# A change to a kernel

A Trainium2 kernel in raw Bass for eight cores. Each change is traced through the code before it is run; then its result is given, and at the end why.

## The inputs

From the reference program:

~~~python
D_MODEL = 1024
BATCH = 1
SEQ = 2048
DEPTH = 1
N_MEM = 256
GLA_HEADS = 4
GLA_DK = D_MODEL // 16
GLA_DV = D_MODEL // 8
GLA_RANK = 16
GLA_GATE_NORM = 16.0
GLA_CHUNK = 64
SB_HEADS = 4
SB_DH = D_MODEL // 16
SB_BLOCK = 128
SB_GROUPS = 8
MEM_HEADS = 4
MEM_DH = D_MODEL // 16
GLA_QK_W = GLA_HEADS * GLA_DK
GLA_V_W = GLA_HEADS * GLA_DV
SB_W = SB_HEADS * SB_DH
MEM_W = MEM_HEADS * MEM_DH
D_MIX = GLA_V_W + SB_W + MEM_W
SPLIT_NAMES = ("gla_q", "gla_k", "gla_v", "gla_gate", "gla_alpha",
               "sb_q", "sb_k", "sb_v", "sb_gate", "mem_q", "mem_gate")
SPLIT_SIZES = (GLA_QK_W, GLA_QK_W, GLA_V_W, GLA_V_W, GLA_RANK,
               SB_W, SB_W, SB_W, SB_W, MEM_W, MEM_W)
D_IN = 3088
ALPHA = (2.0 * DEPTH) ** 0.25
BETA = (8.0 * DEPTH) ** -0.25
LN_EPS = 1e-5
RMS_EPS = 1e-6
kernel_name = "gla_stickbreaking_memxattn_deepnorm_hybrid"
_drawn_inputs = setup_inputs
def setup_inputs(seed: int = 0) -> dict:
    key = jax.random.key(seed)
    ks = jax.random.split(key, 10)
    x = jax.random.normal(ks[0], (BATCH, SEQ, D_MODEL), jnp.float32)
    mem = jax.random.normal(ks[1], (BATCH, N_MEM, D_MODEL), jnp.float32)
    col_scale = np.full((D_IN,), D_MODEL ** -0.5, np.float32)
    off = 0
    for name, n in zip(SPLIT_NAMES, SPLIT_SIZES):
        if name in ("gla_v", "sb_v"):
            col_scale[off:off + n] *= BETA
        off += n
    w_in = jax.random.normal(ks[2], (DEPTH, D_MODEL, D_IN), jnp.float32) * jnp.asarray(col_scale)
    w_alpha2 = jax.random.normal(ks[3], (DEPTH, GLA_RANK, GLA_QK_W), jnp.float32) * GLA_RANK ** -0.5
    b_alpha = 0.1 * jax.random.normal(ks[4], (DEPTH, GLA_QK_W), jnp.float32)
    gla_norm_w = 1.0 + 0.02 * jax.random.normal(ks[5], (DEPTH, GLA_DV), jnp.float32)
    mkv_scale = np.concatenate([np.full((MEM_W,), D_MODEL ** -0.5, np.float32),
                                np.full((MEM_W,), D_MODEL ** -0.5 * BETA, np.float32)])
    w_mem_kv = jax.random.normal(ks[6], (DEPTH, D_MODEL, 2 * MEM_W), jnp.float32) * jnp.asarray(mkv_scale)
    w_out = jax.random.normal(ks[7], (DEPTH, D_MIX, D_MODEL), jnp.float32) * (D_MIX ** -0.5 * BETA)
    ln_g = 1.0 + 0.02 * jax.random.normal(ks[8], (DEPTH, D_MODEL), jnp.float32)
    ln_b = 0.02 * jax.random.normal(ks[9], (DEPTH, D_MODEL), jnp.float32)
    return {"x": x, "mem": mem, "w_in": w_in, "w_alpha2": w_alpha2, "b_alpha": b_alpha,
            "gla_norm_w": gla_norm_w, "w_mem_kv": w_mem_kv, "w_out": w_out,
            "ln_g": ln_g, "ln_b": ln_b}
def setup_inputs(seed=0):
    import zlib
    import numpy as np
    out = dict(_drawn_inputs(seed))
    spreads = {}
    factors = {'mem': 6.657,
     'b_alpha': 6.255,
     'gla_norm_w': 43.02,
     'w_mem_kv': 5.744,
     'ln_g': 8.984,
     'ln_b': 8.555}
    for name, (base, spread) in spreads.items():
        noise = np.random.default_rng([zlib.crc32(name.encode()), seed]).standard_normal(out[name].shape)
        drawn = base * np.exp(spread * noise) if base else spread * noise
        out[name] = __import__('jax').numpy.asarray(drawn.astype(out[name].dtype))
    for name, factor in factors.items():
        out[name] = (out[name] * factor).astype(out[name].dtype)
    return out
~~~

## The kernel

This version passes the check below. Parts that the changes do not touch are left out, as marked.

~~~python
import concourse.bass as bass
from concourse import mybir
from concourse.alu_op_type import AluOpType as ALU
from contextlib import ExitStack
F32 = mybir.dt.float32
F32R = mybir.dt.float32r
I32 = mybir.dt.int32
AX = mybir.AxisListType
ACT = mybir.ActivationFunctionType
CORES = 8
P = 128
T = 2048
D = 1024
KC = D // P
OWN = T // CORES
TILES = OWN // P
NPAIR = T // OWN
NPRE = NPAIR - 1
BANK = 512
N_MEM = 256
GLA_H, DK, DV, RANK = 4, 64, 128, 16
SB_H, DH = 4, 64
# ... lines 23 to 26 left out
HW = SB_H * DH
SCALE = DH ** -0.5
# ... lines 29 to 52 left out
def project_own(nc, ins, ident, later, ones, x_hi, x_lo, x_raw, wk, wvka, q_both, gate, gv, qs, att, kd, end_decay, mem_out, o_sb, state, scratch, units_ps, k_ps):
# ... lines 54 to 57 left out
    unit_at = {name: n for n, name in enumerate(UNITS)}
    item_at = {name: n for n, name in enumerate(ITEMS)}
# ... lines 60 to 63 left out
    dram |= {name: ins["w_own"][n] for n, name in enumerate(D_COLS)}
    dram |= {f"gq{n}": dram["gq"][:, n * D:(n + 1) * D] for n in range(2)}
    dram |= {"gv0": ins["w_gv"][0]} | {f"wvka{n}": ins["w_vka"][n] for n in range(2)}
    LOADS = ["x", "gk", "gq", *ITEMS[ITEMS.index("mq"):]]
    RS = 3
    NB = 2
    with ExitStack() as ctx:
        sb = lambda n, s, d=F32: ctx.enter_context(nc.sbuf_tensor(n, s, d))
        sem = lambda n: ctx.enter_context(nc.semaphore(n))
# ... lines 73 to 83 left out
        logit, soft = o_sb[:, 0:PAIRS, :], o_sb[:, PAIRS:2 * PAIRS, :]
# ... lines 85 to 93 left out
        bank = ctx.enter_context(nc.psum_tensor("own_bank", [P, 5, BANK], F32))
# ... lines 95 to 120 left out
        def act_count(name):
            return BY_ACT.index(name) + 1
        def taken(name):
            if name in TAKEN_BY_ACT:
                return evacuated_act, TAKEN_BY_ACT.index(name) + 1
            return evacuated, TAKEN_BY_DVE.index(name) + 1
        def flat(x):
            return x.rearrange("p k t -> p (k t)")
        def places(name):
# ... lines 130 to 134 left out
            n = "ab".index(at[1])
# ... lines 136 to 140 left out
        def parts(name):
# ... lines 142 to 144 left out
            if name[:-1] in PIECES:
                unit_, n = name[:-1], int(name[-1])
                size = 2 * D // PIECES[unit_]
                raw = quarter_raw(n)[:, D // 2:] if unit_ == "gk" else raw_of(LOADS.index(unit_))[:, n * size:(n + 1) * size]
                return [raw, *(words[:, n * size:(n + 1) * size] for words in places(unit_))]
            raw = raw_of(LOADS.index(name))
# ... lines 151 to 160 left out
        def x_quarter(q, *xs):
            ks = slice(q * KC // XQ, (q + 1) * KC // XQ)
# ... lines 163 to 170 left out
        def head_rows(h):
            return slice(h % 2 * DK, h % 2 * DK + DK)
        @block.sync
        def _(sp):
# ... lines 175 to 180 left out
            for n, name in list(enumerate(LOADS))[RS:]:
# ... lines 182 to 190 left out
        def _(pool):
            nc.gpsimd.memset(places("ga")[0][:, 0:KC * P].bitcast(F32), 0.0).then_inc(pads_set, 1)
            pool.wait_ge(pads_set, 1)
            for pad in mq_pad:
                for half in range(2):
                    rows = slice((1 - half) * DH, (2 - half) * DH)
                    nc.gpsimd.memset(pad[rows, half::2, :].bitcast(F32), 0.0).then_inc(pads_set, 1)
# ... lines 198 to 208 left out
            for l, c in enumerate(LEVELS):
                for n, (base, sign) in enumerate(((0, 1), (c - 1, -1))):
# ... lines 211 to 220 left out
        def _(act):
            load_table(nc, EXP_LN_SET)
            def round_item(name):
# ... lines 224 to 230 left out
                else:
                    n = LOADS.index("gq" if name == "gq1" else name)
# ... lines 233 to 237 left out
                raw, hi, _ = parts(name)
                nc.scalar.activation(hi, raw, ACT.Copy).then_inc(rounded, 1)
            def take(name):
                act.wait_ge(acc_ready, unit_at[name] + 1)
                acc = of_unit(name)
                if name in TAKEN_BY_ACT:
                    if name == "vm":
                        last = nc.scalar.activation(vm, acc, ACT.Copy)
                    elif name == "gv0":
                        last = nc.scalar.activation(gv[:, :, 0:2 * P], acc, ACT.Copy)
                    else:
                        for a in range(2):
                            last = nc.scalar.activation(qk[:, :, W + a * P:W + (a + 1) * P],
                                                        acc[:, a, :].rearrange("p (s t) -> p s t", t=P), ACT.Copy)
                    last.then_inc(evacuated_act, 1)
                    return
                if name == "km":
                    last = nc.scalar.activation(km[0], acc, ACT.Copy)
                else:
                    to = q_both if name == "sq" else mq_pad[0]
                    for half in range(2):
                        rows = slice(half * DH, (half + 1) * DH)
                        last = nc.scalar.activation(to[rows, half::2, :], acc[rows], ACT.Copy)
# ... lines 261 to 269 left out
            def take_g(s):
                act.wait_ge(summed, PAIRS * (s + 1))
                nc.scalar.activation(fac[:, s, FROM_START, :].rearrange("p (a t) -> p a t", t=P),
                                     gsum[:, :, s * P:(s + 1) * P], ACT.Copy, scale=1.0 / GATE_NORM).then_inc(g_copied, 1)
# ... lines 274 to 285 left out
            def copy_probs(s):
# ... lines 287 to 289 left out
                nc.scalar.activation(probsT[:, :, :].rearrange("p (b j) t -> p b j t", b=2),
                                     wide_ps.rearrange("p b (j t) -> p b j t", t=P), ACT.Copy
                                     ).then_inc(pt_done, 1)
            def spread_queries(s):
# ... lines 294 to 298 left out
                for l, c in enumerate(LEVELS):
                    for half in range(2):
                        rows = slice(half * DK, (half + 1) * DK)
                        last = nc.scalar.activation(
                            spread[rows, l, :, half, :].rearrange("p a (b r) -> p a b r", r=c),
                            fac[rows, s, l, :].rearrange("p (a b u r) -> p a b u r", a=PAIRS, u=2, r=c)[:, :, :, 1, :], ACT.Copy)
                    if l % 2 or l == NL - 1:
                        last.then_inc(spread_done, 1)
            for q in range(XQ):
                act.wait_ge(x_loaded[q], 16)
                (hi,), raw = x_quarter(q, x_hi)
                nc.scalar.activation(hi, raw, ACT.Copy).then_inc(x_rounded, 1)
# ... lines 311 to 338 left out
            nc.scalar.activation(kd[:, :], kd_ps, ACT.Copy).then_inc(natural, 1)
# ... lines 340 to 346 left out
        def _(dve):
# ... lines 348 to 351 left out
            def take(name):
# ... lines 353 to 357 left out
                if name in ("sq", "mq"):
                    hi, lo = (q_both, q_both) if name == "sq" else mq_pad
                    for half in range(2):
                        rows = slice(half * DH, (half + 1) * DH)
                        to = slice((1 - half) * DH, (2 - half) * DH) if name == "sq" else rows
                        last = nc.vector.tensor_tensor(lo[to, half::2, :], acc[rows], hi[rows, half::2, :].bitcast(F32),
# ... lines 364 to 379 left out
            def take_memory(s):
# ... lines 381 to 384 left out
                nc.vector.tensor_tensor(mem_out[:, s, :].rearrange("p (h d) -> p h d", d=DH),
                                        mo_ps[:, s, :].rearrange("p (h d) -> p h d", d=DH),
                                        inverse[:, s, :].rearrange("p (h a) -> p h a", a=1).to_broadcast([P, MEM_H, DH]),
# ... lines 388 to 391 left out
            def multiply(s):
                dve.wait_ge(fac_done, s + 1)
                dve.wait_ge(*taken("gq"))
                for l, c in enumerate(LEVELS):
# ... lines 396 to 434 left out
            for a in range(PAIRS):
                last = nc.vector.tensor_scalar(logit[:, a, :], logit_ps[:, a * OWN:(a + 1) * OWN], b2[:, a:a + 1], None, ALU.add)
# ... lines 437 to 443 left out
            for s in range(TILES):
                for a in range(PAIRS):
                    cols = slice(s * P, (s + 1) * P)
                    nc.vector.tensor_tensor_scan(gsum[:, a, cols], unit[:, :], soft[:, a, cols], 0.0, ALU.mult, ALU.add
# ... lines 448 to 473 left out
        def _(pe):
            def run(name, between=(), later_on=()):
# ... lines 476 to 491 left out
                elif name == "gk":
                    for q in range(XQ):
                        pe.wait_ge(x_split, q + 1)
                        pe.wait_ge(*split_done(f"gk{q}"))
                        for a, n in ((a, n) for a in range(2) for n in range(KC // XQ)):
                            k, at_ = q * KC // XQ + n, (q * 2 + a) * KC // XQ + n
                            ws = (w[:, at_ * P:(at_ + 1) * P] for w in (whi, wlo))
                            for i, (w, x) in enumerate(three_passes(*ws, x_hi[:, at, k], x_lo[:, at, k])):
                                last = nc.tensor.matmul(acc[:, a * OWN:(a + 1) * OWN], w, x, start=(k == 0 and a == 0 and i == 0),
                                                        stop=(k == KC - 1 and a == 1 and i == 2), skip_group_check=True)
                elif name in ("vm", "gv0", "sv"):
                    for i in range(2):
# ... lines 504 to 506 left out
                        for k in range(KC):
# ... lines 508 to 511 left out
                            for n, (w, x) in enumerate(three_passes(*ws, x_hi[:, at, k], x_lo[:, at, k])):
                                last = nc.tensor.matmul(acc[:, i * 2 * P:(i + 1) * 2 * P], x[:, i * P:(i + 1) * P], w,
                                                        start=(k == 0 and n == 0), stop=(k == KC - 1 and n == 2))
                else:
                    for a in range(2):
# ... lines 517 to 521 left out
                        for k in range(KC):
# ... lines 523 to 526 left out
                            for n, (w, x) in enumerate(three_passes(*ws, x_hi[:, at, k], x_lo[:, at, k])):
# ... lines 528 to 537 left out
            def scores(s):
# ... lines 539 to 541 left out
                for h in range(MEM_H):
                    out_ = wide_ps[:, h // 2, h % 2 * N_MEM:(h % 2 + 1) * N_MEM]
                    q = [m[:, h, s * P:(s + 1) * P] for m in mq_pad]
                    for n, (a, b) in enumerate(three_passes(*q, km[0][:, h // 2, :], km[1][:, h // 2, :])):
# ... lines 546 to 554 left out
            def memory_output(s):
# ... lines 556 to 558 left out
                for j in range(MEM_H * MB):
                    h, b = j // MB, j % MB
                    last = nc.tensor.matmul(mo_ps[:, s, h * DH:(h + 1) * DH], probsT[:, j, :], vm[:, b, h * DH:(h + 1) * DH],
                                            start=(b == 0), stop=(b == MB - 1))
                last.then_inc(mo_ready, 1)
            def level_bank(s, b):
                pe.wait_ge(spread_done, 4 * s + b + 1)
                if 4 * s + b >= 2:
                    before, of = divmod(4 * s + b - 2, 4)
                    pe.wait_ge(overlaid, before * (NL + 1) + min(2 * of + 2, NL))
                for l in range(2 * b, min(2 * b + 2, NL)):
                    for a in range(PAIRS):
                        at = (l % 2) * W + a * P
                        last = nc.tensor.matmul(lev_ps(b)[:, at:at + P], fac[:, s, l, a * P:(a + 1) * P],
                                                spread[:, l, a, :, :].rearrange("p h r -> p (h r)"), start=True, stop=True)
                last.then_inc(lev_ready, 1)
            def keys_queries(s):
                if s:
                    pe.wait_ge(overlaid, s * (NL + 1))
                for odd in range(2):
                    if odd:
                        pe.wait_ge(even_done, s + 1)
                    for h in range(odd, GLA_H, 2):
                        rows, a = head_rows(h), h // 2
                        last = nc.tensor.matmul(kq_ps[:, h * P:(h + 1) * P], qk[rows, s, a * P:(a + 1) * P],
                                                qk[rows, s, W + a * P:W + (a + 1) * P], start=True, stop=True)
                    last.then_inc(kq_ready if odd else even_done, 1)
            def turn_keys():
                pe.wait_ge(made, 5)
                pe.wait_ge(m_done, 1)
                for a in range(PAIRS):
                    last = nc.tensor.transpose(kd_ps[:, a * P:(a + 1) * P], fac[:, 0, TO_END, a * P:(a + 1) * P], ident[:])
                last.then_inc(turned, 1)
            run("gk")
            run("ga")
            run("gq", [logits])
            run("mq")
            run("sq")
            run("gv0")
            run("km")
            run("vm")
            run("sv", [lambda: scores(0)])
            level_bank(0, 0)
            level_bank(0, 1)
            turn_probs(0)
            keys_queries(0)
            turn_keys()
            scores(1)
            level_bank(0, 2)
            level_bank(0, 3)
            level_bank(1, 0)
            level_bank(1, 1)
            memory_output(0)
            run("sk", [lambda: level_bank(1, 2), lambda: level_bank(1, 3)], [lambda: turn_probs(1), lambda: keys_queries(1)])
            memory_output(1)
def stick_prefix(nc, ins, x_hi, x_lo, x_raw, wk, wvka, q_both, v_ps, kt_ps, ident, k_all, ga_all, o_sb, gate, w2_raw, w2, low_0, k_ps):
    NUNIT = NPAIR * SB_H
    SIG, PROD = 2, 3
    RS = 2
# ... lines 618 to 623 stand in the diff
        ps = lambda n, s: ctx.enter_context(nc.psum_tensor(n, s, F32))
        sem = lambda n: ctx.enter_context(nc.semaphore(n))
        k_both, k_lo = (sb(n, [P, 2, SB_H, OWN], F32R) for n in ("k_both", "k_lo"))
        v_both = sb("v_both", [P, 2, 2, SB_H, 2, DH], F32R)
        beta = sb("beta", [P, SIG, TILES, OWN])
        keep = sb("keep", [P, SIG, TILES, OWN])
        prod = sb("prod", [P, PROD, TILES, OWN + 1])
        carry = sb("carry", [P, SB_H, TILES])
        wT = [sb(f"wT_{part}", [P, 2, 2, TILES, P], F32R) for part in ("hi", "lo")]
        zs, tb, ob = ps("zs", [P, 2, BANK]), ps("tb", [P, BANK]), ps("ob", [P, SB_H, OWN])
        loaded = [sem(f"pre_loaded{s}") for s in range(RS)]
        gw_rounded, gw_split, gate_ready, gate_sig, gate_taken = (sem(n) for n in (
            "gw_rounded", "gw_split", "gate_ready", "gate_sig", "gate_taken"))
        x_rounded, x_split = sem("pre_x_rounded"), sem("pre_x_split")
        kt_ready, kt_rounded, kt_taken = sem("kt_ready"), sem("kt_rounded"), sem("kt_taken")
        k_copied, k_padded = sem("k_copied"), sem("k_padded")
        v_ready, v_rounded, v_taken = sem("v_ready"), sem("v_rounded"), sem("v_taken")
        k_ready, k_taken = sem("k_ready"), sem("k_taken")
        z_ready, sig_done, masked = sem("z_ready"), sem("sig_done"), sem("masked")
        scanned, carried, w_done, w_turned = sem("scanned"), sem("carried"), sem("w_done"), sem("w_turned")
        wt_rounded, wt_done, av_done, o_moved = sem("wt_rounded"), sem("wt_done"), sem("av_done"), sem("o_moved")
        w2_loaded, w2_rounded, w2_split = sem("w2_loaded"), sem("w2_rounded"), sem("w2_split")
        low_set, low_turned, low_rounded, low_done = (sem(n) for n in (
            "low_0_set", "low_0_turned", "low_0_rounded", "low_0_done"))
        block = ctx.enter_context(nc.Block())
        HEAD_ROWS = [(slice(half * DH, (half + 1) * DH), slice(half, None, 2)) for half in range(2)]
        QUARTERS = SB_H
        def near_x():
            raw = x_raw[:, (NPRE + NG + 1) % RS, 0:2 * D].rearrange("p (i d) -> p i d", d=D)
            return raw, x_hi[:, 0].rearrange("p k t -> p (k t)").rearrange("p (i d) -> p i d", d=D)
        def load_done(n):
            return loaded[n % RS], (n // RS + (n % RS > 0)) * 16
        def quarter(j, h):
            ks = slice(h * KC // QUARTERS, (h + 1) * KC // QUARTERS)
            raw = x_raw[:, (j - 1) % RS, 0:2 * D].rearrange("p (k t) -> p k t", t=OWN)
            return raw[:, ks], x_hi[:, j % 2, ks], x_lo[:, j % 2, ks]
        def gate_weights(g):
            raw = x_raw[:, (NPRE + g) % RS, 0:2 * D]
            if g == 0:
                return raw, *(x[:, (LAST - 1) % 2].rearrange("p k t -> p (k t)") for x in (x_hi, x_lo))
            if g in (1, V1):
                return raw, *(w[:, :, :, :].rearrange("p a k c -> p (a k c)") for w in wk)
            flat = (w[:, :, :].rearrange("p k c -> p (k c)") for w in wvka)
            return raw, *(w[:, (g - 2) * 2 * D:(g - 1) * 2 * D] for w in flat)
        def gate_bank(g):
            return (kt_ps, v_ps)[g % 2][:, :].rearrange("p (a s t) -> p a s t", a=2, s=TILES)
        def gate_view(g):
            return gate[:, :, 2 * g:2 * g + 2, :].rearrange("p s a t -> p a s t")
        @block.sync
        def _(sp):
            for n in range(1, NPRE + NG + 2):
                if RS < n < NPRE + RS:
                    sp.wait_ge(x_split, QUARTERS * (n - RS))
                elif n >= NPRE + RS:
                    sp.wait_ge(gw_split, n - NPRE - RS + 1)
                if n < NPRE:
                    src = ins["xT"][n].rearrange("p k t -> p (k t)")
                elif n < NPRE + NG:
                    src = ins["w_gate"][n - NPRE]
# ... lines 683 to 689 left out
            sp.wait_ge(*load_done(NPRE + NG + 1))
        @block.gpsimd
        def _(pool):
            for (_, heads), (others, _) in zip(HEAD_ROWS, HEAD_ROWS[::-1]):
                nc.gpsimd.memset(k_lo[others, :, heads, :].bitcast(F32), 0.0).then_inc(k_padded, 1)
            pool.wait_ge(k_padded, 2)
            nc.gpsimd.memset(low_0[:, :].bitcast(F32), 1.0).then_inc(low_set, 1)
            for n in range(SB_H):
                pool.wait_ge(sig_done, n + 1)
                for t in range(TILES):
                    for buf, fill in ((beta, 0.0), (keep, 1.0)):
                        part = buf[:, n % SIG, t, :]
                        last = nc.gpsimd.affine_select(out=part, in_=part, compare_op=ALU.is_gt, fill=fill, base=t * P,
                                                       pattern=[[-1, OWN]], channel_multiplier=1)
                last.then_inc(masked, 1)
            pool.wait_ge(low_set, 1)
        @block.scalar
        def _(act):
            def round_x(j, h):
                act.wait_ge(*load_done(j - 1))
                if j > 2:
                    act.wait_ge(k_ready, 2 * (j - 2))
                raw, hi, _ = quarter(j, h)
                nc.scalar.activation(hi, raw, ACT.Copy).then_inc(x_rounded, 1)
            def sigmoids(n):
                act.wait_ge(z_ready, n + 1)
                if n >= SIG:
                    act.wait_ge(w_done, n - SIG + 1)
                s = n % SIG
                z = zs[:, n % 2, :].rearrange("p (t k) -> p t k", t=TILES)
                nc.scalar.activation(beta[:, s], z, ACT.Sigmoid, scale=SCALE)
                nc.scalar.activation(keep[:, s], z, ACT.Sigmoid, scale=-SCALE).then_inc(sig_done, 1)
            def round_keys(j):
                if j:
                    act.wait_ge(kt_ready, j)
                if j >= 2:
                    act.wait_ge(z_ready, SB_H * (j - 1))
                for rows, heads in HEAD_ROWS:
                    last = nc.scalar.activation(k_both[rows, j % 2, heads, :], kt_ps[rows, :].rearrange("p (a t) -> p a t", a=2), ACT.Copy)
                last.then_inc(kt_rounded, 1)
            def round_values(j):
                if j:
                    act.wait_ge(v_ready, j)
                if j >= 2:
                    act.wait_ge(av_done, SB_H * (j - 1))
                nc.scalar.activation(v_both[:, j % 2, :, :, 0, :], v_ps[:, :].rearrange("p (i h d) -> p i h d", i=2, d=DH),
                                     ACT.Copy).then_inc(v_rounded, 1)
            def take_gla(j, i):
                act.wait_ge(k_ready, 2 * (j - 1) + i + 1)
                nc.scalar.activation(k_all[:, j - 1, i, :], k_ps[:, 0:HW], ACT.Copy)
                nc.scalar.activation(ga_all[:, j - 1, i, :], k_ps[:, HW:HW + RANK], ACT.Copy).then_inc(k_taken, 1)
            def round_wT(n):
                act.wait_ge(w_turned, n + 1)
                if n >= 2:
                    act.wait_ge(av_done, n - 1)
                nc.scalar.activation(wT[0][:, n % 2], tb[:, :].rearrange("p (i t q) -> p i t q", i=2, t=TILES), ACT.Copy
                                     ).then_inc(wt_rounded, 1)
            def round_gate_weights(g):
                n = NPRE + g
                act.wait_ge(*load_done(n))
                act.wait_ge(*((k_ready, 2 * (NPRE - 1)), (kt_ready, NPRE), (k_ready, 2 * NPRE), (k_ready, 2 * NPRE),
                              (gate_ready, 2))[g])
# ... lines 752 to 759 stand in the diff
                    last = nc.scalar.activation(gate_view(g)[:, a], gate_bank(g)[:, a], ACT.Sigmoid)
                last.then_inc(gate_sig, 1)
            round_keys(0)
            sigmoids(0)
            round_values(0)
            sigmoids(1)
            for n in range(NUNIT):
                j, h = divmod(n, SB_H)
                if n + 2 < NUNIT:
                    sigmoids(n + 2)
                if h == 0 and j >= 1:
                    take_gla(j, 1)
                if h == 1 and j + 1 < NPAIR:
                    round_keys(j + 1)
                if h == 2 and j + 1 < NPAIR:
                    take_gla(j + 1, 0)
                if j == LAST and 0 < h < NG:
                    gate_sigmoid(h - 1)
                if n == NUNIT - 1:
                    act.wait_ge(*load_done(NPRE + NG + 1))
                    act.wait_ge(gate_ready, 1)
# ... lines 781 to 786 stand in the diff
                    act.wait_ge(w2_loaded, 16)
                    nc.scalar.activation(w2[:, :], w2_raw[:, :], ACT.Copy).then_inc(w2_rounded, 1)
                if (j, h) == (LAST, 1):
                    act.wait_ge(low_set, 1)
                    act.wait_ge(low_turned, 1)
                    for rows in (slice(0, RANK), slice(HALF, HALF + RANK)):
                        last = nc.scalar.activation(low_0[rows, :], k_ps[0:RANK, :], ACT.Copy)
                    last.then_inc(low_rounded, 1)
                if j + 2 < NPAIR:
                    round_x(j + 2, h)
                if h == 3 and j + 1 < NPAIR:
                    round_values(j + 1)
# ... lines 799 to 806 stand in the diff
                dve.wait_ge(x_rounded, QUARTERS * (j - 2) + h + 1)
                raw, hi, lo = quarter(j, h)
                nc.vector.tensor_tensor(lo, raw, hi.bitcast(F32), ALU.subtract).then_inc(x_split, 1)
            def split_keys(j):
                dve.wait_ge(kt_rounded, j + 1)
                for rows, heads in HEAD_ROWS:
                    last = nc.vector.tensor_tensor(k_lo[rows, j % 2, heads, :], kt_ps[rows, :].rearrange("p (a t) -> p a t", a=2),
                                                   k_both[rows, j % 2, heads, :].bitcast(F32), ALU.subtract)
                last.then_inc(kt_taken, 1)
                for (rows, heads), (others, _) in zip(HEAD_ROWS, HEAD_ROWS[::-1]):
                    last = nc.vector.tensor_copy(k_both[others, j % 2, heads, :], k_both[rows, j % 2, heads, :].bitcast(F32))
                last.then_inc(k_copied, 1)
            def split_values(j):
                dve.wait_ge(v_rounded, j + 1)
                nc.vector.tensor_tensor(v_both[:, j % 2, :, :, 1, :], v_ps[:, :].rearrange("p (i h d) -> p i h d", i=2, d=DH),
                                        v_both[:, j % 2, :, :, 0, :].bitcast(F32), ALU.subtract).then_inc(v_taken, 1)
            def weights(n):
                j, s, ring = n // SB_H, n % PROD, n % SIG
                if j == 0:
                    dve.wait_ge(masked, n + 1)
                else:
                    dve.wait_ge(sig_done, n + 1)
                if n >= PROD:
                    dve.wait_ge(w_turned, n - PROD + 1)
                before = carry[:, n % SB_H, :].rearrange("p (t a) -> p t a", a=1)
                if j == 0:
                    nc.vector.memset(prod[:, s, :, OWN:OWN + 1], 1.0)
                else:
                    dve.wait_ge(carried, n - SB_H + 1)
                    nc.vector.tensor_copy(prod[:, s, :, OWN:OWN + 1], before)
                for t in range(TILES):
                    k = keep[:, ring, t, :][:, ::-1]
                    last = nc.vector.tensor_tensor_scan(prod[:, s, t, 0:OWN][:, ::-1], k, k,
                                                        1.0 if j == 0 else before[:, t, :], ALU.mult, ALU.bypass)
                last.then_inc(scanned, 1)
                dve.wait_ge(scanned, n + 1)
                nc.vector.tensor_copy(before, prod[:, s, :, 0:1]).then_inc(carried, 1)
                nc.vector.tensor_tensor(prod[:, s, :, 1:OWN + 1], beta[:, ring], prod[:, s, :, 1:OWN + 1],
                                        ALU.mult).then_inc(w_done, 1)
            def split_wT(n):
                dve.wait_ge(wt_rounded, n + 1)
                nc.vector.tensor_tensor(wT[1][:, n % 2], tb[:, :].rearrange("p (i t q) -> p i t q", i=2, t=TILES),
# ... lines 849 to 857 stand in the diff
                    view = gate_view(g)[:, a]
                    last = nc.vector.tensor_tensor(view, view, gate_bank(g)[:, a], ALU.mult)
                last.then_inc(gate_taken, 1)
            def split_gate_weights(g):
                dve.wait_ge(gw_rounded, g + 1)
                raw, hi, lo = gate_weights(g)
                nc.vector.tensor_tensor(lo, raw, hi.bitcast(F32), ALU.subtract).then_inc(gw_split, 1)
            split_keys(0)
            split_values(0)
            weights(0)
            for n in range(NUNIT):
                j, h = divmod(n, SB_H)
                if n + 1 < NUNIT:
# ... lines 871 to 882 stand in the diff
                    nc.vector.tensor_tensor(w2[HALF:STACK, :], w2_raw[HALF:STACK, :], w2[HALF:STACK, :].bitcast(F32), ALU.subtract
                                            ).then_inc(w2_split, 1)
                if (j, h) == (LAST, 1):
# ... lines 886 to 896 stand in the diff
                xs, todo = (x_hi[:, j % 2], x_lo[:, j % 2]), []
                def group(out, operands, wait, signal):
                    for n, (a, b) in enumerate(operands):
                        todo.append((out, a, b, n == 0, n == len(operands) - 1, wait if n == 0 else None,
                                     signal if n == len(operands) - 1 else None))
                def keys(a):
                    ops = [(w[:, k, :], x[:, k, :]) for k in range(KC) for w, x in three_passes(wk[0][:, a], wk[1][:, a], *xs)]
                    group(kt_ps[:, a * OWN:(a + 1) * OWN], ops, (kt_taken, j) if a == 0 else None, kt_ready if a else None)
                def by_token(out, i, cols, wait, signal):
                    ops = [(x[:, k, i * P:(i + 1) * P], w[:, k, cols]) for k in range(KC) for w, x in three_passes(*wvka, *xs)]
                    group(out, ops, wait, signal)
                def gla(i):
                    by_token(k_ps[:, 0:HW + RANK], i, slice(HW, VKA), (k_taken, 2 * (j - 1) + i), k_ready)
                if j == 1:
                    gla(0)
                for a in range(2):
                    keys(a)
                if j > 1:
                    gla(0)
                for i in range(2):
                    by_token(v_ps[:, i * HW:(i + 1) * HW], i, slice(0, HW), (v_taken, j) if i == 0 else None,
                             v_ready if i else None)
                gla(1)
                return todo
            def gate_products(g):
                out, todo = (kt_ps, v_ps)[g % 2], []
                whi, wlo = (w.rearrange("p (a k c) -> p a k c", a=2, c=P) for w in gate_weights(g)[1:])
                free = (gate_taken, g - 1) if g >= 2 else ((kt_taken, v_taken)[g], NPAIR)
                for a in range(2):
                    ops = [op for k in range(KC) for op in three_passes(whi[:, a, k], wlo[:, a, k], x_hi[:, X_OWN, k], x_lo[:, X_OWN, k])]
                    for n, (w, x) in enumerate(ops):
                        first, last = n == 0, n == len(ops) - 1
                        todo.append((out[:, a * OWN:(a + 1) * OWN], w, x, first, last, free if first and a == 0 else None,
                                     gate_ready if last and a else None))
                return todo
            def run(todo, first, end):
                for n in range(first, min(end, len(todo))):
                    out, a, b, start, stop, wait, signal = todo[n]
                    if wait and wait[1]:
                        pe.wait_ge(*wait)
                    last = nc.tensor.matmul(out, a, b, start=start, stop=stop)
                    if signal:
                        last.then_inc(signal, 1)
            def scores(n):
                j, h = divmod(n, SB_H)
                if h == 0:
                    pe.wait_ge(kt_taken, j + 1)
                    pe.wait_ge(k_copied, j + 1)
                if n == 0:
                    pe.wait_ge(k_padded, 2)
                if n >= 2:
                    pe.wait_ge(sig_done, n - 1)
                for t in range(TILES):
                    out, queries = zs[:, n % 2, t * OWN:(t + 1) * OWN], slice(t * P, (t + 1) * P)
                    nc.tensor.matmul(out, q_both[:, h, queries], k_both[:, j % 2, h, :], start=True, stop=False)
                    last = nc.tensor.matmul(out, q_both[:, h, queries], k_lo[:, j % 2, h, :], start=False, stop=True)
                last.then_inc(z_ready, 1)
            def turn(n):
# ... lines 955 to 962 left out
            def weighted_sum(n):
                j, h = divmod(n, SB_H)
# ... lines 965 to 967 left out
                for i in range(2):
                    for part in range(2):
                        last = nc.tensor.matmul(ob[:, h, :], v_both[:, j % 2, i, h, :, :].rearrange("p b d -> p (b d)"),
                                                wT[part][:, n % 2, i].rearrange("p t q -> p (t q)"),
                                                start=(n < SB_H and h % 2 == 0 and i == 0 and part == 0),
                                                stop=(j == NPAIR - 1 and h % 2 == 1 and i == 1 and part == 1),
                                                skip_group_check=True)
                last.then_inc(av_done, 1)
# ... lines 976 to 989 left out
            for n in range(NUNIT):
                j, h = divmod(n, SB_H)
                if j < LAST:
                    todo = products(j + 1)[0 if j else AT_START:]
                    share = len(todo) // SB_H
# ... lines 995 to 997 left out
                half = len(todo) // 2
                if n + 2 < NUNIT:
                    scores(n + 2)
                if 1 <= j < LAST and h == 0:
                    pe.wait_ge(x_split, QUARTERS * j)
                if j == LAST:
                    pe.wait_ge(gw_split, h + 1)
                if (j, h) == (LAST, 1):
                    turn_low()
                if n == NUNIT - 1:
                    half = len(todo)
                run(todo, 0, half)
                turn(n)
                run(todo, half, len(todo))
# ... lines 1012 to 1014 left out
            weighted_sum(NUNIT - 1)
def gla_prefix(nc, ins, x_hi, x_lo, x_words, wk, k_all, ga_all, ident, later, ones, w2, low_0, k_ps, state, gate, gv, mem_out, o_sb, w_raw, loads):
    with ExitStack() as ctx:
        sb = lambda n, s, d=F32: ctx.enter_context(nc.sbuf_tensor(n, s, d))
        ps = lambda n, s: ctx.enter_context(nc.psum_tensor(n, s, F32))
        sem = lambda n: ctx.enter_context(nc.semaphore(n))
# ... lines 1021 to 1058 left out
        def low_columns(b):
            cols = slice((b - 1) * BANK, min(b * BANK, NPRE * OWN - BANK))
            return cols, mt[0:RANK].rearrange("p k c -> p (k c)")[:, cols]
        @block.sync
        def _(sp):
# ... lines 1064 to 1077 left out
        def _(pool):
# ... lines 1079 to 1083 left out
            for b in range(1, KC // 2):
# ... lines 1085 to 1087 left out
                cols, _ = low_columns(b)
# ... lines 1089 to 1091 left out
        def _(act):
# ... lines 1093 to 1104 left out
            def round_la(p):
# ... lines 1106 to 1108 left out
                nc.scalar.activation(la_parts[0][:, p % 2], la[:, p % 2], ACT.Copy).then_inc(la_rounded, 1)
# ... lines 1110 to 1114 left out
            def round_kd(p):
# ... lines 1116 to 1118 left out
                nc.scalar.activation(kd_hi[:, p % 2], dec[:, p % 2], ACT.Copy).then_inc(kd_rounded, 1)
            def round_x(p, i):
# ... lines 1121 to 1124 left out
                nc.scalar.activation(x_hi[:, p % 2, i], x_raw[p % 2][:, i], ACT.Copy).then_inc(x_rounded, 1)
# ... lines 1126 to 1128 left out
            for b in range(1, KC // 2):
                act.wait_ge(low_turned, b)
                cols, turned = low_columns(b)
                nc.scalar.activation(low_t[0:RANK, cols], turned, ACT.Copy).then_inc(low_rounded, 1)
# ... lines 1133 to 1145 left out
            for p in range(1, NPRE):
# ... lines 1147 to 1157 left out
                if p == NPRE - 3:
                    act.wait_ge(ahead_gated, 2)
                    act.wait_ge(v1_ready, 1)
                    nc.scalar.activation(g_hi[:, :, GLA_H:KC], gate[:, :, GLA_H:KC], ACT.Copy).then_inc(ahead_rounded, 1)
            act.wait_ge(later_loaded, 16 * len(loads))
            act.wait_ge(v1_ready, 1)
            for n, k in enumerate(W_EARLY):
                nc.scalar.activation(early_parts(wk)[0][:, n], w_raw[:, k], ACT.Copy).then_inc(w_rounded, 1)
            act.wait_ge(m_done, NPRE)
            for b in range(0, KC // 2, 2):
                nc.scalar.activation(mt_sb[:, 2 * b:2 * b + 2, :], mt[:, 2 * b:2 * b + 2, :], ACT.Copy).then_inc(mt_taken[0], 1)
        @block.vector
        def _(dve):
# ... lines 1171 to 1219 left out
            gate_ahead(GLA_H, o_sb[:, 0::2, :].rearrange("p c (s t) -> p s c t", t=P))
# ... lines 1221 to 1238 left out
            for n, k in enumerate(W_EARLY):
# ... lines 1240 to 1246 left out
            for half in range(2):
                rows = slice(half * DK, (half + 1) * DK)
                nc.vector.tensor_copy(state[rows, 0, :, :], s_ps[rows, :, half * DV:(half + 1) * DV]).then_inc(s_done, 1)
# ... lines 1250 to 1252 left out
        def _(pe):
# ... lines 1254 to 1270 left out
            def sums(p, i):
# ... lines 1272 to 1280 left out
                for n, (a, b) in enumerate(ops):
# ... lines 1282 to 1284 left out
            def outer(p, i, ks):
                pe.wait_ge(x_split, 2 * p + i + 1)
                pe.wait_ge(kd_split, p + 1)
                for k in ks:
# ... lines 1289 to 1292 left out
                    cols = slice(k * P, (k + 1) * P)
                    ops = three_passes(x_hi[:, p % 2, i, cols], x_lo[:, p % 2, i, cols], kd_hi[:, p % 2, i, :], kd_lo[:, p % 2, i, :])
                    for n, (x, kd) in enumerate(ops):
# ... lines 1296 to 1300 left out
            def own_values(i, ks=range(KC)):
                for k in ks:
                    cols = slice(k * 2 * P, (k + 1) * 2 * P)
                    for n, (w, x) in enumerate(three_passes(wv1[0][:, cols], wv1[1][:, cols], own_hi[:, k], own_lo[:, k])):
# ... lines 1305 to 1342 left out
            for a in range(PAIRS):
                rows = slice(a * P, (a + 1) * P)
                for k in range(KC):
                    if a == 0 and k % 2 == 0:
                        pe.wait_ge(mt_taken[k // 2 % 2], k // 4 + 1)
                    last = nc.tensor.matmul(s_ps[:, a, :], mt_sb[:, k, rows], wv_raw[a][:, k * 2 * DV:(k + 1) * 2 * DV],
# ... lines 1349 to 1354 left out
def subtract_references(engine, fac, n):
    g = fac[:, n, FROM_START, :]
    for l, c in enumerate(LEVELS):
# ... lines 1358 to 1363 left out
def finish_own(nc, ident, gate, gv, qs, att, kd, end_decay, o_sb, state, x_hi, x_lo, wk, w_raw, x_own, nw, ln_w, ln_c, out):
# ... lines 1365 to 1368 left out
    with ExitStack() as ctx:
        sb = lambda n, s, d=F32: ctx.enter_context(nc.sbuf_tensor(n, s, d))
        sem = lambda n: ctx.enter_context(nc.semaphore(n))
        hi_place = sb("wo_hi", [P, KC - EARLY, D], F32R)
        lo_places = [x[:, 0:2].rearrange("p s k t -> p (s k t)").rearrange("p (n d) -> p n d", d=D) for x in (x_hi, x_lo)]
        def w_parts(k):
            n = W_ORDER.index(k)
# ... lines 1376 to 1382 left out
        mixed = o_sb[:, :, :].rearrange("p h t -> p (h t)").rearrange("p (s c) -> p s c", s=TILES)
# ... lines 1384 to 1390 left out
        bank = ctx.enter_context(nc.psum_tensor("mix_bank", [P, 8, BANK], F32))
# ... lines 1392 to 1404 left out
        HALVES = slice(0, D // 2), slice(D // 2, D)
# ... lines 1406 to 1408 left out
        def head_rows(h):
            return slice(h % 2 * DK, h % 2 * DK + DK)
        @block.gpsimd
        def _(pool):
            pool.wait_ge(scaled, 1)
            nc.gpsimd.tensor_tensor(y[:, 0, :], y[:, 0, :], ln_c[:, :], ALU.add).then_inc(shifted, 1)
        @block.scalar
        def _(act):
            def round_w(first, end):
                for k in W_ORDER[first:end]:
                    nc.scalar.activation(w_parts(k)[0], w_raw[:, k, :], ACT.Copy).then_inc(w_rounded, 1)
# ... lines 1420 to 1429 left out
            def round_gated(s):
                act.wait_ge(gated_done, s + 1)
                nc.scalar.activation(g_hi[:, s, 0:GLA_H], gated[:, s, 0:GLA_H], ACT.Copy).then_inc(hi_done, 1)
# ... lines 1433 to 1448 left out
            nc.scalar.activation(y[:, 0, :], y[:, 0, :], ACT.Copy, scale=rstd[:, 0:1]).then_inc(scaled, 1)
# ... lines 1450 to 1452 left out
            for half in range(2):
                act.wait_ge(final, half + 1)
                act.dma_start(out[1, :, HALVES[half]], y[:, 1, HALVES[half]]).then_inc(out_stored, 16)
            act.wait_ge(out_stored, 48)
        @block.vector
        def _(dve):
            nc.vector.memset(eps[:, 0:1], RMS_EPS).then_inc(consts_set, 1)
            nc.vector.memset(eps[:, 1:2], LN_EPS).then_inc(consts_set, 1)
            def update_state():
                dve.wait_ge(st_ready, 1)
                for a in range(PAIRS):
                    last = nc.vector.scalar_tensor_tensor(state[:, 1, a, :], state[:, 0, a, :], end_decay[:, a:a + 1],
                                                          st_ps[:, a * DV:(a + 1) * DV], ALU.mult, ALU.add)
# ... lines 1466 to 1471 left out
            def refine(n, step, counter, root, value, scale, addend):
# ... lines 1473 to 1475 left out
                nc.vector.tensor_scalar(v, value, scale, addend, ALU.mult, ALU.add).then_inc(counter, 1)
# ... lines 1477 to 1480 left out
                nc.vector.scalar_tensor_tensor(root, a, 1.5, root, ALU.add, ALU.mult).then_inc(counter, 1)
# ... lines 1482 to 1497 left out
            def residual(s, c):
                dve.wait_ge(y_ready, 2 * s + c + 1)
                cols = HALVES[c]
                nc.vector.scalar_tensor_tensor(y[:, s, cols], x_own[:, s, cols], ALPHA, y_ps(s, c), ALU.mult, ALU.add
# ... lines 1502 to 1528 left out
            for half in range(2):
                nc.vector.scalar_tensor_tensor(y[:, 1, HALVES[half]], y[:, 1, HALVES[half]], rstd[:, 1:2], ln_c[:, HALVES[half]],
                                               ALU.mult, ALU.add).then_inc(final, 1)
        @block.tensor
        def _(pe):
# ... lines 1534 to 1539 left out
            def attend(s):
                if s:
                    pe.wait_ge(st_done, 1)
                for h in (0, 2, 1, 3):
                    rows, a = head_rows(h), h // 2
                    if h == 1:
                        pe.wait_ge(o_even, s + 1)
                    nc.tensor.matmul(o_bank[s][:, h * DV:(h + 1) * DV], qs[rows, s, a * P:(a + 1) * P],
                                     state[rows, s, a, :], start=True, stop=False)
# ... lines 1549 to 1558 left out
            def project(s, c, k):
                n = W_ORDER.index(k)
# ... lines 1561 to 1563 left out
                for i, (g, w) in enumerate(ops):
# ... lines 1565 to 1568 left out
            for n, k in enumerate(AHEAD):
# ... lines 1570 to 1587 left out
def hybrid_layer(nc, ins, out):
    with ExitStack() as ctx:
        tensor = lambda c, n, s, d=F32: c.enter_context(nc.sbuf_tensor(n, s, d))
        two = lambda c, n, s: [tensor(c, f"{n}_{part}", s, F32R) for part in ("hi", "lo")]
# ... lines 1592 to 1602 left out
        o_sb = sb("o_sb", [P, SB_H, OWN])
# ... lines 1604 to 1610 left out
        with ExitStack() as first:
            wvka = two(first, "wvka", [P, KC, VKA])
            q_both = first.enter_context(nc.sbuf_tensor("q_both", [P, SB_H, OWN], F32R))
            v_ps, kt_ps = (first.enter_context(nc.psum_tensor(n, [P, BANK], F32)) for n in ("v_ps", "kt_ps"))
            project_own(nc, ins, ident, later, ones, x_hi, x_lo, x_raw, wk, wvka, q_both, gate, gv, qs, att, kd, end_decay, mem_out, o_sb, state, k_all, (v_ps, kt_ps), k_ps)
            stick_prefix(nc, ins, x_hi, x_lo, x_raw, wk, wvka, q_both, v_ps, kt_ps, ident, k_all, ga_all, o_sb, gate, w2_raw, w2_parts, low_0, k_ps)
# ... lines 1617 to 1623 left out
        gla_prefix(nc, ins, x_hi, x_lo, x_raw, wk, k_all, ga_all, ident, later, ones, w2_parts, low_0, k_ps, state, gate, gv, mem_out, o_sb, w_raw, loads)
        middle.close()
        finish_own(nc, ident, gate, gv, qs, att, kd, end_decay, o_sb, state, x_hi, x_lo, wk, w_raw, x_own, nw, ln_w, ln_c, out)
# ... lines 1627 to 1631 left out
def lay_out(inputs):
# ... lines 1633 to 1635 left out
    rows = lambda w: w.reshape(KC, P, -1).transpose(1, 0, 2)
# ... lines 1637 to 1646 left out
    shared = {
# ... lines 1648 to 1650 left out
        "w_mem": np.stack([chunks(w_kv[:, 0:HW]), rows(w_kv[:, HW:2 * HW]).reshape(P, 2 * D)]),
        "w_gv": np.stack([rows(cols(GV + n * 2 * P, 2 * P)).reshape(P, 2 * D) for n in range(2)]),
        "w_ga": np.concatenate([rows(cols(GA, RANK)).reshape(P, KC * RANK), a["b_alpha"][0].reshape(PAIRS, P).T], axis=1),
        "w_k": chunks(cols(SK, HW)),
        "w_vka": rows(vka).reshape(P, 2, KC // 2 * VKA).transpose(1, 0, 2),
        "memT": rows(mem.T),
        "w_alpha2": np.concatenate([a["w_alpha2"][0]] * 2), "gla_norm_w": a["gla_norm_w"],
        "w_out": rows(a["w_out"][0]), "ln_g": a["ln_g"], "ln_b": a["ln_b"],
# ... lines 1659 to 1661 left out
    for c in range(CORES):
        pairs = [x[(c - j) * OWN:(c - j + 1) * OWN] if j <= c else np.zeros((OWN, D), x.dtype) for j in range(NPAIR)]
        by_tile = [pair.reshape(2, P, D).transpose(1, 0, 2) for pair in pairs]
        xT = np.stack([rows(pair.T) for pair in pairs])
# ... lines 1666 to 1675 left out
~~~

## The check

Each version is built for the chip and then run in the instruction-level simulator with its race detector on. The run must end, and the outputs must be finite and agree with the reference within bounds. A version can fail by a data race, a semaphore race, a deadlock, NaN or inf, wrong values, a read of memory that it has not written, or a refusal by the build. The simulator fills memory that was never written with NaN and refuses most reads of bytes that still belong to an earlier tile.

## Change 1, to the kernel above

~~~diff
--- before.py
+++ after.py
@@ -618,6 +618,7 @@
     NG = len(GATE_COLS)
     LAST = NPAIR - 1
     V1 = NG
+    OUT_STEPS = slice(0, 2), slice(2, 4)
     GATE_STEPS = [(LAST - 1, 0), (LAST - 1, 2), (LAST, 0), (LAST, 1), (LAST, 2)]
     with ExitStack() as ctx:
         sb = lambda n, s, d=F32: ctx.enter_context(nc.sbuf_tensor(n, s, d))
@@ -752,8 +753,9 @@
                 raw, hi, _ = gate_weights(g)
                 nc.scalar.activation(hi, raw, ACT.Copy).then_inc(gw_rounded, 1)
             def move_output(c):
-                act.wait_ge(av_done, NUNIT - 2 + 2 * c)
-                nc.scalar.activation(o_sb[0:DH, 2 * c:2 * c + 2, :], ob[DH:2 * DH, 2 * c:2 * c + 2, :], ACT.Copy).then_inc(o_moved, 1)
+                heads = OUT_STEPS[c]
+                act.wait_ge(av_done, SB_H * LAST + heads.stop)
+                nc.scalar.activation(o_sb[0:DH, heads, :], ob[DH:2 * DH, heads, :], ACT.Copy).then_inc(o_moved, 1)
             def gate_sigmoid(g):
                 act.wait_ge(gate_ready, g + 1)
                 for a in range(2):
@@ -781,6 +783,7 @@
                     raw, hi = near_x()
                     for i in range(2):
                         last = nc.scalar.activation(hi[:, i], raw[:, i], ACT.Copy)
+                    move_output(0)
                     gate_sigmoid(NG - 1)
                 round_wT(n)
                 if n == SB_H:
@@ -799,8 +802,7 @@
                 if (j, h) in GATE_STEPS:
                     round_gate_weights(GATE_STEPS.index((j, h)))
             load_table(nc, EXP_LN_SET)
-            for c in range(2):
-                move_output(c)
+            move_output(1)
         @block.vector
         def _(dve):
             def split_x(j, h):
@@ -849,9 +851,8 @@
                                         wT[0][:, n % 2].bitcast(F32), ALU.subtract).then_inc(wt_done, 1)
             def sum_output(c):
                 dve.wait_ge(o_moved, c + 1)
-                for half, (rows, _) in enumerate(HEAD_ROWS):
-                    h = 2 * c + half
-                    nc.vector.tensor_tensor(o_sb[rows, 2 * c, :], ob[0:DH, h, :], o_sb[0:DH, h, :], ALU.add)
+                for h in range(SB_H)[OUT_STEPS[c]]:
+                    nc.vector.tensor_tensor(o_sb[HEAD_ROWS[h % 2][0], h // 2 * 2, :], ob[0:DH, h, :], o_sb[0:DH, h, :], ALU.add)
             def take_gate(g):
                 dve.wait_ge(gate_sig, g + 1)
                 for a in range(2):
@@ -871,12 +872,18 @@
                     weights(n + 1)
                 if h == 1 and j + 1 < NPAIR:
                     split_keys(j + 1)
+                if divmod(n - 1, SB_H) in GATE_STEPS:
+                    split_gate_weights(GATE_STEPS.index(divmod(n - 1, SB_H)))
+                if n == NUNIT - 1:
+                    sum_output(0)
+                    for g in (NG - 2, NG - 1):
+                        take_gate(g)
                 split_wT(n)
                 if j + 2 < NPAIR:
                     split_x(j + 2, h)
                 if h == 3 and j + 1 < NPAIR:
                     split_values(j + 1)
-                if j == LAST and 0 < h < NG:
+                if j == LAST and 0 < h < NG - 1:
                     take_gate(h - 1)
                 if n == SB_H:
                     dve.wait_ge(w2_rounded, 1)
@@ -886,11 +893,7 @@
                     dve.wait_ge(low_rounded, 1)
                     nc.vector.tensor_tensor(low_0[LO_ROW:LO_ROW + RANK, :], k_ps[0:RANK, :], low_0[0:RANK, :].bitcast(F32),
                                             ALU.subtract).then_inc(low_done, 1)
-                if (j, h) in GATE_STEPS:
-                    split_gate_weights(GATE_STEPS.index((j, h)))
-            take_gate(NG - 1)
-            for c in range(2):
-                sum_output(c)
+            sum_output(1)
         @block.tensor
         def _(pe):
             def products(j):
~~~

### Trace

1. The hunks, in order.
   - `OUT_STEPS` holds the head slices 0:2 and 2:4.
   - `move_output(c)` (ACT) has a new threshold form and new slices of `ob` and `o_sb`.
   - ACT calls `move_output(0)` at n = 31, between the near-x rounding and `gate_sigmoid(NG - 1)`. Only `move_output(1)` stays after the loop.
   - `sum_output(c)` (DVE) loops over heads with `h // 2 * 2` as destination index.
   - The DVE loop runs `split_gate_weights` one iteration later, after `weights(n + 1)`. At n = 31 it then runs `sum_output(0)`, `take_gate(NG-2)` and `take_gate(NG-1)` before `split_wT(31)`.
   - The in-loop `take_gate` is narrowed to `0 < h < NG - 1`.
   - The DVE tail keeps only `sum_output(1)`.

2. Constants. NPAIR = 8, LAST = 7, NUNIT = 32, NPRE = 7. `GATE_STEPS` has five entries ending with V1 = NG, so NG = 4. The steps are n = 24, 26, 28, 29, 30.

3. `move_output` thresholds: `SB_H * LAST + heads.stop` gives 28+2 = 30 and 28+4 = 32. The old form gave 30 and 32. `weighted_sum` increments `av_done` once per unit, so 30 covers units 0 to 29, whose last two are heads 0 and 1 of j = 7. The values read are final.

4. Does the earlier read of `ob` meet a PE write in its bank? `ob` is [P, 4, 256] fp32. A head takes 1024 B, so heads 0 and 1 fill one 2 KiB bank and heads 2 and 3 the next. The allocation `zs` (2 banks), `tb` (1), `ob` (2), beside three single-bank tensors, keeps these on bank boundaries. Units 30 and 31 write only the second bank. As the Trainium skill's PSUM page says, collisions are per bank × quadrant, so PE in the second bank and ACT in the first do not collide. The start flag is set only for n < 4, so no later clearing touches the first bank. This closes.

5. DVE against ACT on `ob`: `sum_output(0)` has `dve.wait_ge(o_moved, c + 1)`, so ACT's read of the first bank is complete before DVE reads it. ACT's `move_output(1)` reads the second bank and writes `o_sb[0:64, 2:4]`. DVE's `sum_output(0)` reads `o_sb[0:64, 0:2]` and writes `o_sb[:, 0]`. Disjoint bytes and banks.

6. `sum_output` indices. c = 0: h = 0 writes rows 0:64 of `o_sb[:, 0]`, h = 1 writes rows 64:128 of `o_sb[:, 0]` from `o_sb[0:64, 1]`. c = 1: h = 2, 3 write index 2. The old `2 * c` gave 0 and 2 as well. Neither instruction reads what its neighbour wrote. Each takes one PSUM input and one SBUF input, which is legal on VectorE.

7. Does moving `split_gate_weights` later starve anyone? DVE now splits g = 0, 1, 2, 3, 4 at n = 25, 27, 29, 30, 31. PE waits `gw_split` for 1, 2, 3, 4 at n = 28, 29, 30, 31. The tight cases are these.
   - PE n = 30 needs split 2 at DVE n = 29. Before it comes `weights(30)`, needing `sig_done` 31 (ACT n = 28, from scores on PE n = 28) and `w_turned` 28. The split needs `gw_rounded` 3, at the end of ACT n = 28. None needs PE n = 30.
   - PE n = 31 needs split 3 at DVE n = 30. `weights(31)` needs `sig_done` 32 (ACT n = 29) and `w_turned` 29. `gw_rounded` 4 comes at the end of ACT n = 29. To reach n = 30, DVE passes `split_wT(29)` and `take_gate(0)`, both fed by ACT n = 29. No cycle.

8. The loads. For n ≥ 9, SP waits `gw_split` ≥ n − 8. Load 9 needs split 0 (DVE 25) and serves ACT's rounding at n = 28. Load 10 needs split 1 (DVE 27) and serves ACT n = 29. Load 11 needs split 2 (DVE 29), which precedes `split_wT(29)`, and serves ACT at the end of n = 30. Load 12 needs split 3 (DVE 30) and serves near-x at ACT n = 31. `x_raw` slots remain guarded, because a load never precedes the split of its slot's previous contents.

9. Late splits against reuse of hi/lo buffers. g = 0 lives in `x_hi`/`x_lo` slot 0; near-x rewrites `x_hi[:, 0]` after `gate_ready` 1, which PE reaches only after `gw_split` 1 and its own reads. g = 4 reuses `wk`; ACT waits `gate_ready` 2, which follows `gw_split` 2 and the g = 1 reads. DVE's lo write waits `gw_rounded` 5. Both are ordered.

10. The n = 31 knot. ACT runs `gate_sigmoid(2)` (`gate_ready` 3, PE n = 30), waits for load 12, runs `move_output(0)` (`av_done` 30), runs `gate_sigmoid(3)` (`gate_ready` 4), then `round_wT(31)` (`w_turned` 32). DVE runs split 4 (`gw_rounded` 5, end of ACT 30), `sum_output(0)` (`o_moved` 1), `take_gate(2)` and `take_gate(3)` (`gate_sig` 3 and 4), then `split_wT(31)`.
    PE at n = 31 sets `half = len(todo)`, so all of gate product 3 precedes `turn(31)`. Its waits are `gw_split` 4 and `gate_taken` 2.
    Is `gate_taken` 2 still produced early enough? The narrowed test gives h = 1 and 2, so `take_gate(0)` is at DVE 29 and `take_gate(1)` at DVE 30. Yes, both precede DVE 31.

11. Could `av_done` 30 depend on ACT or DVE at n = 31? The call placing `weighted_sum` in the PE loop is in omitted lines 1012 to 1014. The printed tail has only `weighted_sum(NUNIT - 1)`, so the loop covers units 0 to 30 by its end. Unit 29 needs `wT` of 29, made by ACT and DVE at n = 29. Even after product 3 and `turn(31)`, PE reaches it without ACT or DVE 31: `turn(31)` needs `w_done` 32 (DVE 30) and at most the release of `tb` by `wt_done` 31 (DVE 30). The printed dependencies contain no cycle.

12. PSUM for the gates: `take_gate(2)` reads `kt_ps` after `gate_sig` 3, while PE product 3 and `gate_sigmoid(3)` use `v_ps`. `take_gate(3)` reads `v_ps` only after `gate_sig` 4. Each take occurs once, in order 0, 1, 2, 3. No bank is shared unordered.

13. Is `o_sb` free at the earlier moment? Its earlier printed use, `logit` and `soft`, is in `project_own`, a finished block. The gate operations between use `gate`. The later users, `gla_prefix` and `finish_own`, come after this block. Copy between the sigmoids is safe: the Trainium skill's ScalarE page puts copy in every table set.

14. Weighing. The riskiest access is ACT's read of `ob` heads 0 and 1 while PE accumulates heads 2 and 3; `act.wait_ge(av_done, SB_H * LAST + heads.stop)` and the two-heads-per-bank layout close it. The longest new wait chain, at n = 31, resolves because `gate_taken` 2 and `gw_split` 4 are both reached at DVE n = 30. No fault was found, so the version is expected to pass, with small doubt left by the omitted PE lines.

Verdict before the run: it passes the check (chance of passing: 93 in 100).

### Result

The version passed the check. It also gave the right result on a Trainium2 chip.

## Why change 1 passed

A near version failed with a data race:

~~~text
PsumBankConflict: PSUM bank conflict (core 0): PE WRITE(ob) and the earlier DVE READ(ob) both use PSUM bank 7, partitions 0-31, and nothing orders them: the earlier instruction is DVE instruction #369 and engine PE is only synchronized with DVE instructions through #368.
Prior Instruction I-2056 : DVE TensorTensor wait:S[o_moved]>=2 out=[dt.float32@o_sb_set+512:[[1024, 64], [1, 256]]] in=[dt.float32@ob_set+512:[[1024, 64], [1, 256]], dt.float32@o_sb_set+512:[[1024, 64], [1, 256]]] op=AluOpType.add 
[cut]
~~~

From that version to this one:

~~~diff
--- before.py
+++ after.py
@@ -619,5 +619,5 @@
     LAST = NPAIR - 1
     V1 = NG
-    OUT_STEPS = slice(0, 2), slice(2, 3), slice(3, 4)
+    OUT_STEPS = slice(0, 2), slice(2, 4)
     GATE_STEPS = [(LAST - 1, 0), (LAST - 1, 2), (LAST, 0), (LAST, 1), (LAST, 2)]
     with ExitStack() as ctx:
@@ -803,6 +803,5 @@
                     round_gate_weights(GATE_STEPS.index((j, h)))
             load_table(nc, EXP_LN_SET)
-            for c in (1, 2):
-                move_output(c)
+            move_output(1)
         @block.vector
         def _(dve):
@@ -895,6 +894,5 @@
                     nc.vector.tensor_tensor(low_0[LO_ROW:LO_ROW + RANK, :], k_ps[0:RANK, :], low_0[0:RANK, :].bitcast(F32),
                                             ALU.subtract).then_inc(low_done, 1)
-            for c in (1, 2):
-                sum_output(c)
+            sum_output(1)
         @block.tensor
         def _(pe):
~~~

The place most easily broken is a bank of `ob`. A head is 256 fp32, 1 KiB, so the result fits heads 0 and 1 sharing one 2 KiB bank and heads 2 and 3 the next. The rule, from the PSUM skill page and the message, is that two engines on one bank × quadrant must be ordered whatever the columns.

`OUT_STEPS = slice(0, 2), slice(2, 4)` cuts at the bank boundary. `act.wait_ge(av_done, SB_H * LAST + heads.stop)` then waits for 30 before the first bank is touched and 32 before the second. Units 30 and 31 write only heads 2 and 3, so PE has made its last write to a bank before ACT or DVE reads it.

The near version had `slice(2, 3), slice(3, 4)`. Its step 1 waited for 31, so DVE's add for head 2, the printed `wait:S[o_moved]>=2` reading `ob_set+512`, could start while `weighted_sum(NUNIT - 1)` wrote head 3 in the same bank. The message names exactly this: "PE WRITE(ob) and the earlier DVE READ(ob) both use PSUM bank 7". Disjoint columns did not help. The message as cut names only `ob`, but the code fixes the PE write: after `av_done` 31 the only write to `ob` left is unit 31, head 3. The passing version's one remaining step, `move_output(1)`, waits for all 32 units.

The trace in hindsight. The forecast was right. Steps 3 and 4 decided it: thresholds 30 and 32, with two heads per bank and the cut between banks. The near version's message supports the bank layout behind step 4.



Step 11 rested on left-out lines: the `turn` body and the place of `weighted_sum` in the PE loop. The run ending settles its doubt about a cycle at n = 31 and step 7's about the late splits, and the clean detector run settles the slot and buffer reuse of steps 8 and 9.

To carry over. When an evacuation of PSUM is split so that part of it starts before the last matmuls, and PE does not wait for that part's reads, check that each part's wait covers every later PE write to the same bank and quadrant, as the cut on a 2 KiB bank boundary lets it do here, since unordered accesses to disjoint columns of one bank and quadrant still conflict.
